# A change to a kernel

A Trainium2 kernel in raw Bass. Each change is traced through the code before it is run; then its result is given, and at the end why.

## The inputs

From the reference program:

~~~python
D_MODEL = 1024
BATCH = 1
SEQ = 512
DEPTH = 2
D_MIX = D_MODEL
A_WIDTH = D_MIX // 2
B_WIDTH = D_MIX - A_WIDTH
A_HEADS = 4
A_HEAD_DIM = A_WIDTH // A_HEADS
CHUNK = 128
B_HEADS = 4
B_VAL_DIM = B_WIDTH // B_HEADS
B_KEY_DIM = B_VAL_DIM // 2
QK_WIDTH = B_HEADS * B_KEY_DIM
GATE_RANK = 16
GATE_NORMALIZER = 16.0
N_IN = 2 * A_WIDTH + 2 * QK_WIDTH + 2 * B_WIDTH + 2 * GATE_RANK
D_FF = 2816
CONV_WIDTH = 3
EPS = 1e-6
kernel_name = "hybrid_gmlp_gla_convffn_encoder"
_drawn_inputs = setup_inputs
def setup_inputs(seed: int = 0) -> dict:
    key = jax.random.key(seed)
    ks = jax.random.split(key, 20)
    f32 = jnp.float32
    nrm = lambda k, shape, scale: jax.random.normal(k, shape, f32) * scale
    return {
        "x": nrm(ks[0], (BATCH, SEQ, D_MODEL), 1.0),
        "g_mix": 1.0 + nrm(ks[1], (DEPTH, D_MODEL), 0.02),
        "w_in": nrm(ks[2], (DEPTH, D_MODEL, N_IN), D_MODEL ** -0.5),
        "w_s": nrm(ks[3], (DEPTH, A_HEADS, CHUNK, CHUNK), CHUNK ** -0.5),
        "b_s": 1.0 + nrm(ks[4], (DEPTH, A_HEADS, CHUNK), 0.1),
        "ln_g": 1.0 + nrm(ks[5], (DEPTH, A_HEADS, A_HEAD_DIM), 0.02),
        "ln_b": nrm(ks[6], (DEPTH, A_HEADS, A_HEAD_DIM), 0.02),
        "w_gate_f": nrm(ks[7], (DEPTH, GATE_RANK, QK_WIDTH), GATE_RANK ** -0.5),
        "b_gate_f": nrm(ks[8], (DEPTH, QK_WIDTH), 0.1),
        "w_gate_b": nrm(ks[9], (DEPTH, GATE_RANK, QK_WIDTH), GATE_RANK ** -0.5),
        "b_gate_b": nrm(ks[10], (DEPTH, QK_WIDTH), 0.1),
        "g_gla": 1.0 + nrm(ks[11], (DEPTH, B_HEADS, B_VAL_DIM), 0.02),
        "w_out": nrm(ks[12], (DEPTH, D_MIX, D_MODEL), D_MIX ** -0.5),
        "g_ffn": 1.0 + nrm(ks[13], (DEPTH, D_MODEL), 0.02),
        "w_up": nrm(ks[14], (DEPTH, D_MODEL, 2 * D_FF), D_MODEL ** -0.5),
        "conv_w": nrm(ks[15], (DEPTH, CONV_WIDTH, 2 * D_FF), CONV_WIDTH ** -0.5),
        "conv_b": nrm(ks[16], (DEPTH, 2 * D_FF), 0.02),
        "w_down": nrm(ks[17], (DEPTH, D_FF, D_MODEL), D_FF ** -0.5),
        "g_final": 1.0 + nrm(ks[18], (D_MODEL,), 0.02),
    }
def setup_inputs(seed=0):
    import zlib
    import numpy as np
    out = dict(_drawn_inputs(seed))
    spreads = {}
    factors = {'ln_g': 4.7,
     'ln_b': 4.745,
     'b_gate_f': 3.6,
     'b_gate_b': 3.343,
     'g_gla': 5.315,
     'g_ffn': 2.988,
     'conv_b': 3.093,
     'g_final': 2.906}
    for name, (base, spread) in spreads.items():
        noise = np.random.default_rng([zlib.crc32(name.encode()), seed]).standard_normal(out[name].shape)
        drawn = base * np.exp(spread * noise) if base else spread * noise
        out[name] = __import__('jax').numpy.asarray(drawn.astype(out[name].dtype))
    for name, factor in factors.items():
        out[name] = (out[name] * factor).astype(out[name].dtype)
    return out
~~~

## The kernel

This version passes the check below. Parts that the changes do not touch are left out, as marked.

~~~python
from contextlib import ExitStack
import concourse.bass as bass
from concourse import mybir
F32 = mybir.dt.float32
F32R = mybir.dt.float32r
U32 = mybir.dt.uint32
ALU = mybir.AluOpType
ACT = mybir.ActivationFunctionType
P = 128
D, S, DEPTH = 1024, 512, 2
KT = D // P
CH = S // P
HEADS, DK = 4, 64
RANK = 16
DFF = 2816
FT = DFF // P
FULL_PARTS = 2
LAST_TILES = FT - FULL_PARTS * KT
EPS = 1e-6
RING = 4
SLAB = KT * P
N_K, N_Q, N_VB, N_VA, N_U, N_G, N_OUT = 0, 2, 4, 8, 12, 16, 20
N_FFN = N_OUT + KT
PART = 3 * KT
N_LAST = N_FFN + FULL_PARTS * PART
NS = N_LAST + 2 * LAST_TILES + KT
assert NS % RING == 0 and N_FFN % RING == 0 and N_LAST % RING == 0 and LAST_TILES % 2 == 0
SIDE = (["rankT", "sum", "spread"] + [f"z{t}" for t in range(4)] + [f"cum{t}" for t in range(4)]
        + [f"tail{c}" for c in range(4)] + ["keys0", "keys1"] + [f"state{s}" for s in range(3)]
        + [f"score_{d}{h}" for h in range(4) for d in "fb"] + [f"o{h}" for h in range(4)]
        + ["mix0", "mix1", "osum", "mix2", "mix3"] + [f"ospread{h}" for h in range(4)]
        + ["ffn_sum", "ffn_spread"])
NSIDE = len(SIDE)
def encoder(nc, xT, slabs, rank_w, gate_w, spatial_w, spatial_b, ln_gb, gains, gla_gain, conv, consts, outT):
    with ExitStack() as ctx:
        def sb(name, shape, dt=F32):
            return ctx.enter_context(nc.sbuf_tensor(name, shape, dt))
        def sem(name):
            return ctx.enter_context(nc.semaphore(name))
# ... lines 40 to 44 left out
        with nc.sbuf_tensor("u", [P, 4 * S], F32) as u:
            pass
        feat2_hi = sb("feat2_hi", [P, 4 * S], F32R)
        with nc.sbuf_tensor("va", [P, 4 * S], F32) as va:
            pass
        feat2_lo = sb("feat2_lo", [P, 4 * S], F32R)
# ... lines 51 to 53 left out
        arena = sb("arena", [P, 23 * S])
        rstdT = sb("rstdT", [P, S])
        ssq = sb("ssq", [P, S])
        rankT = sb("rankT", [2 * RANK + 1, S])
        rank_raw = sb("rank_raw", [P, DEPTH * KT * 2 * RANK])
        RW = KT * 2 * RANK
        rank_hi = sb("rank_hi", [P, RW + P - 2 * RANK], F32R)
        rank_lo = sb("rank_lo", [P, RW + P - 2 * RANK], F32R)
        gate_sb = sb("gate_sb", [2 * RANK + 1, 4 * P])
        spatial_sb = sb("spatial_sb", [P, HEADS * P])
        spatial_b_sb = sb("spatial_b_sb", [P, HEADS * P])
        ln_sb = sb("ln_sb", [P, 2 * HEADS * P])
        gains_sb = sb("gains_sb", [P, (2 * DEPTH + 1) * KT])
        gla_sb = sb("gla_sb", [P, DEPTH * HEADS])
        conv_sb = sb("conv_sb", [P, DEPTH * FT * 8])
        consts_sb = sb("consts_sb", [P, 5 * P])
        ones = sb("ones", [P, P])
        eps = sb("eps", [P, 1])
        std = sb("std", [P, CH])
        rstd = sb("rstd", [P, CH])
# ... lines 74 to 76 left out
        ln_std = sb("ln_std", [P, 16])
        ln_rstd = sb("ln_rstd", [P, 16])
        o_std = sb("o_std", [P, 16])
        o_rstd = sb("o_rstd", [P, 16])
        ident, upto, since, after, before = (consts_sb[:, i * P:(i + 1) * P] for i in range(5))
        def slot(i, n=1):
            return arena[:, i * S:(i + n) * S]
        kT, qT = [slot(0), slot(1)], [slot(2), slot(3)]
        A = [slot(h) for h in range(4)]
# ... lines 86 to 88 left out
        softplus = [slot(12 + t) for t in range(4)]
        qd = [slot(8 + t) for t in range(4)]
        diag = slot(11)
        odiag = [slot(8 + h) for h in range(4)]
        ki = [slot(12 + t) for t in range(4)]
        g = ki
        sq = slot(12)
        vb = [slot(16 + t) for t in range(4)]
        mt = vb
        state = arena[:, 20 * S:23 * S].rearrange("p (s d r e) -> p s d r e", s=3, d=2, r=2)
        YW = S + 2
# ... lines 100 to 102 left out
        acc = [ctx.enter_context(nc.psum_tensor(f"acc{i}", [P, S], F32)) for i in range(RING)]
        side_banks = [ctx.enter_context(nc.psum_tensor(f"side{i}", [P, S], F32)) for i in range(RING)]
        side_at = {name: i for i, name in enumerate(SIDE)}
        def side(name):
            return side_banks[side_at[name] % RING]
        def featT(hi, k):
            if k < 4:
                return (feat_hi if hi else feat_lo)[:, k * S:(k + 1) * S]
            return (feat2_hi if hi else feat2_lo)[:, (k - 4) * S:(k - 3) * S]
        def xg_out(m):
            return slot(12 + m)
        x_loaded = [sem(f"x_loaded{i}") for i in range(4)]
        gains_loaded, vec_loaded, par_loaded = sem("gains_loaded"), sem("vec_loaded"), sem("par_loaded")
        raw_loaded = [sem(f"raw_loaded{i}") for i in range(RING)]
        hi_done, lo_done = sem("hi_done"), sem("lo_done")
        group_used = sem("group_used")
        acc_ready = sem("acc_ready")
        side_ready = sem("side_ready")
        setup_done = sem("setup_done")
        rank_hi_done, rank_lo_done = sem("rank_hi_done"), sem("rank_lo_done")
        xg_hi_done, xg_ready = sem("xg_hi_done"), sem("xg_ready")
        sq_done, ssq_added = sem("sq_done"), sem("ssq_added")
        std_done, rstd_done = sem("std_done"), sem("rstd_done")
        diag_done, rstdT_done = sem("diag_done"), sem("rstdT_done")
# ... lines 127 to 142 left out
        mixed, u_mixed = sem("mixed"), sem("u_mixed")
        o_std_done, o_rstd_done, odiag_done = sem("o_std_done"), sem("o_rstd_done"), sem("odiag_done")
        o_normed, o_gated = sem("o_normed"), sem("o_gated")
        feat_hi_done, feat_ready = sem("feat_hi_done"), sem("feat_ready")
        x_done = sem("x_done")
# ... lines 148 to 152 left out
        NF = KT + FT
        NX = 4 * KT
        NY = 2 * FT
        def on_its_own(eng):
            eng.sem_inc(waits_passed, 1)
        block = ctx.enter_context(nc.Block())
        @block.sync
        def _(sp):
            def load_slab(L, q, j):
                sp.wait_ge(lo_done, L * NS + q * RING + (j + 1))
                sp.dma_start(w_raw[:, j * SLAB:(j + 1) * SLAB],
                             slabs[bass.ds(L * NS + q * RING + j, 1), :, :].rearrange("o p n -> (o p) n")
                             ).then_inc(raw_loaded[j], 16)
            with sp.Fori(0, DEPTH) as L:
                for j in range(RING):
                    load_slab(L, 0, j)
                for dst, src in (
                        (gate_sb[:, :], gate_w[bass.ds(L, 1), :, :].rearrange("o p n -> (o p) n")),
                        (spatial_sb[:, :], spatial_w[bass.ds(L, 1), :, :].rearrange("o p n -> (o p) n")),
                        (spatial_b_sb[:, :], spatial_b[bass.ds(L, 1), :].broadcast_to([P, HEADS * P])),
                        (ln_sb[:, :], ln_gb[bass.ds(L, 1), :].broadcast_to([P, 2 * HEADS * P]))):
                    sp.dma_start(dst, src).then_inc(par_loaded, 16)
                with sp.Fori(1, NS // RING) as q:
                    for j in range(RING):
                        load_slab(L, q, j)
            for m in range(KT):
                sp.wait_ge(final_done, m + 1)
                sp.dma_start(outT[m * P:(m + 1) * P, :], xg_out(m)).then_inc(out_stored, 16)
            sp.wait_ge(out_stored, 16 * KT)
        @block.gpsimd
        def _(pool):
            pool.memset(ones[:, :], 1.0).then_inc(setup_done, 1)
            for part in (rank_hi, rank_lo):
                pool.memset(part[:, RW:RW + P - 2 * RANK].bitcast(F32), 0.0).then_inc(setup_done, 1)
            pool.memset(eps[:, :], EPS).then_inc(lo_done, RING)
            with pool.Fori(0, DEPTH * NS // RING) as q:
                for j in range(RING):
                    w = slice(j * SLAB, (j + 1) * SLAB)
                    pool.wait_ge(hi_done, q * RING + (j + 1))
                    pool.tensor_tensor(w_lo[:, w], w_raw[:, w], w_hi[:, w].bitcast(F32),
                                       ALU.subtract).then_inc(lo_done, 1)
        @block.scalar
        def _(act):
            def split_hi(n, j):
                w = slice(j * SLAB, (j + 1) * SLAB)
                act.activation(w_hi[:, w], w_raw[:, w], ACT.Copy).then_inc(hi_done, 1)
            def split_after(L, n):
                j = n % RING if isinstance(n, int) else None
                split_next(L, n, j)
            def split_next(L, n, j):
                act.wait_ge(raw_loaded[j], 16 * (L * (NS // RING)) + 16 * (n // RING + 2))
                split_hi(n, j)
            def gain_hi(m, r):
                act.activation(xg_hi[:, bass.ds(m * S, S)], x[:, bass.ds(m * S, S)], ACT.Copy,
                               scale=gains_sb[:, bass.ds(r * KT + m, 1)]).then_inc(xg_hi_done, 1)
            def square(m, r):
                act.wait_ge(ssq_added, r * (KT + 1) + m + 1)
                on_its_own(act)
                act.activation(sq, x[:, bass.ds(m * S, S)], ACT.Square).then_inc(sq_done, 1)
            def emit(m, r, x_count):
                act.wait_ge(*x_count)
                on_its_own(act)
                gain_hi(m, r)
                square(m, r)
            def root(L, name, done, count, r_ap, scale, n):
                act.wait_ge(side_ready, count)
                act.activation(r_ap, side(name)[:, 0:n], ACT.Sqrt, bias=eps[:, 0:1], scale=scale).then_inc(done, 1)
            act.dma_start(gains_sb[:, :], gains).then_inc(gains_loaded, 16)
            for c in range(4):
                rows = xT[c * 2 * P:(c + 1) * 2 * P, :].rearrange("(k p) s -> p k s", p=P)
                act.dma_start(x[:, c * 2 * S:(c + 1) * 2 * S].rearrange("p (k s) -> p k s", k=2),
                              rows).then_inc(x_loaded[c], 16)
            act.dma_start(consts_sb[:, :], consts).then_inc(vec_loaded, 16)
            act.dma_start(rank_raw[:, :], rank_w).then_inc(vec_loaded, 16)
            act.dma_start(gla_sb[:, :], gla_gain).then_inc(vec_loaded, 16)
            act.dma_start(conv_sb[:, :], conv).then_inc(vec_loaded, 16)
            act.wait_ge(gains_loaded, 16)
            for m in range(KT):
                act.wait_ge(x_loaded[m // 2], 16)
                gain_hi(m, 0)
                if m % 2 == 0:
                    act.wait_ge(raw_loaded[m // 2], 16)
                    split_hi(m // 2, m // 2)
            for m in range(KT):
                square(m, 0)
            with act.Fori(0, DEPTH) as L:
                def acc_at(n):
                    act.wait_ge(acc_ready, L * NS + n)
                def side_wait(name):
                    act.wait_ge(side_ready, L * NSIDE + (side_at[name] + 1))
                act.wait_ge(vec_loaded, 16 * 4)
                act.activation(rank_hi[:, 0:RW], rank_raw[:, bass.ds(L * RW, RW)],
                               ACT.Copy).then_inc(rank_hi_done, 1)
                acc_at(1)
                split_after(L, 0)
                root(L, "sum", std_done, L * NSIDE + 2, std[:, :], 1.0 / D, CH)
                acc_at(2)
                split_after(L, 1)
                side_wait("spread")
                act.activation(rstdT[:, :], side("spread")[:, :], ACT.Copy).then_inc(rstdT_done, 1)
                acc_at(3)
                split_after(L, 2)
# ... lines 255 to 360 left out
                with act.Fori(0, KT // RING) as q:
                    for j in range(RING):
                        m = q * RING + j
                        act.wait_ge(acc_ready, L * NS + q * RING + (N_OUT + j + 1))
                        act.wait_ge(raw_loaded[j], 16 * (L * (NS // RING)) + 16 * q + 16 * (N_OUT // RING + 2))
                        split_hi(None, j)
                        emit(m, L * 2 + 1, (x_done, L * NX + m + (1 + RING)))
                root(L, "ffn_sum", std_done, L * NSIDE + (side_at["ffn_sum"] + 1), std[:, :], 1.0 / D, CH)
                side_wait("ffn_spread")
                act.activation(rstdT[:, :], side("ffn_spread")[:, :], ACT.Copy).then_inc(rstdT_done, 1)
                def up_quad(slab, tile, feat):
                    for b in range(2):
# ... lines 373 to 389 left out
                def down(slab, step, last):
                    with act.Fori(0, KT // RING) as q:
                        for j in range(RING):
                            m = q * RING + j
                            act.wait_ge(acc_ready, L * NS + slab + q * RING + (j + 1))
                            if not last:
                                act.wait_ge(raw_loaded[j], 16 * (L * (NS // RING)) + 4 * slab + 16 * q + 32)
                                split_hi(None, j)
                            else:
                                with act.If(L * NS + q * RING + (slab + j + RING) < DEPTH * NS):
                                    act.wait_ge(raw_loaded[j], 16 * (L * (NS // RING)) + 4 * slab + 16 * q + 32)
                                    split_hi(None, j)
                                emit(m, L * 2 + 2, (x_done, L * NX + m + (NX - KT + 1 + RING)))
                with act.Fori(0, FULL_PARTS) as part:
                    for half, dst in ((0, feat_hi), (1, feat2_hi)):
                        with act.Fori(0, 2) as q:
                            up_quad(part * PART + q * RING + (N_FFN + half * 8), part * KT + q * 2 + half * 4,
                                    lambda b: dst[:, bass.ds(q * (2 * S) + b * S, S)])
                    down(part * PART + (N_FFN + 2 * KT), None, False)
                for q in range(LAST_TILES // 2):
                    up_quad(N_LAST + q * RING, FULL_PARTS * KT + 2 * q, lambda b: featT(True, 2 * q + b))
                down(N_LAST + 2 * LAST_TILES, None, True)
            root(DEPTH, "sum", std_done, DEPTH * NSIDE + 1, std[:, :], 1.0 / D, CH)
            act.wait_ge(side_ready, DEPTH * NSIDE + 2)
            act.activation(rstdT[:, :], side("spread")[:, :], ACT.Copy).then_inc(rstdT_done, 1)
        @block.vector
        def _(dve):
            def gain_lo(m, r):
                w = bass.ds(m * S, S)
                dve.wait_ge(xg_hi_done, r * KT + m + 1)
                dve.scalar_tensor_tensor(out=xg_lo[:, w], in0=x[:, w], scalar=gains_sb[:, bass.ds(r * KT + m, 1)],
                                         in1=xg_hi[:, w].bitcast(F32), op0=ALU.mult,
                                         op1=ALU.subtract).then_inc(xg_ready, 1)
            def add_square(m, r):
                dve.wait_ge(sq_done, r * KT + m + 1)
                dve.wait_ge(ssq_added, r * (KT + 1) + m + 1)
                dve.tensor_tensor(ssq[:, :], ssq[:, :], sq, ALU.add).then_inc(ssq_added, 1)
            def emit(m, r):
                gain_lo(m, r)
                add_square(m, r)
            def token_scale(r):
                dve.wait_ge(std_done, r + 1)
                dve.reciprocal(rstd[:, :], std[:, :]).then_inc(rstd_done, 1)
                dve.wait_ge(rstd_done, r + 1)
                dve.tensor_tensor(diag.rearrange("p (c i) -> p c i", c=CH),
                                  ident.unsqueeze(1).broadcast_to([P, CH, P]),
                                  rstd[:, :].unsqueeze(2).broadcast_to([P, CH, P]), ALU.mult).then_inc(diag_done, 1)
                dve.memset(ssq[:, :], 0.0).then_inc(ssq_added, 1)
            dve.memset(ssq[:, :], 0.0).then_inc(ssq_added, 1)
            dve.memset(rankT[2 * RANK:2 * RANK + 1, :], 1.0).then_inc(setup_done, 1)
            dve.sem_inc(x_done, RING)
            dve.wait_ge(gains_loaded, 16)
            for m in range(KT):
                gain_lo(m, 0)
            for m in range(KT):
                add_square(m, 0)
            with dve.Fori(0, DEPTH) as L:
                def acc_at(n):
                    dve.wait_ge(acc_ready, L * NS + n)
                def side_wait(name):
                    dve.wait_ge(side_ready, L * NSIDE + (side_at[name] + 1))
                dve.wait_ge(rank_hi_done, L + 1)
                dve.tensor_tensor(rank_lo[:, 0:RW], rank_raw[:, bass.ds(L * RW, RW)],
                                  rank_hi[:, 0:RW].bitcast(F32), ALU.subtract).then_inc(rank_lo_done, 1)
                token_scale(L * 2)
                dve.wait_ge(rstdT_done, L * 2 + 1)
                side_wait("rankT")
                dve.tensor_tensor(rankT[0:2 * RANK, :], side("rankT")[0:2 * RANK, :], rstdT[0:2 * RANK, :],
                                  ALU.mult).then_inc(rankT_done, 1)
                for t in range(2):
                    acc_at(N_K + t + 1)
                    dve.tensor_tensor(kT[t], acc[t][:, :], rstdT[:, :], ALU.mult).then_inc(kT_done, 1)
                for t in range(2):
                    acc_at(N_Q + t + 1)
# ... lines 464 to 550 left out
                def scale_g(h):
                    acc_at(N_G + h + 1)
                    dve.tensor_tensor(g[h], acc[h][:, :], rstdT[:, :], ALU.mult).then_inc(g_lin, 1)
                def mix(h):
                    side_wait(f"mix{h}")
                    dve.tensor_tensor(mt[h].rearrange("p (c i) -> p c i", c=CH),
                                      side(f"mix{h}")[:, :].rearrange("p (c i) -> p c i", c=CH),
                                      spatial_b_sb[:, h * P:(h + 1) * P].unsqueeze(1).broadcast_to([P, CH, P]),
                                      ALU.add).then_inc(mixed, 1)
                    dve.wait_ge(mixed, L * 4 + (h + 1))
                    dve.wait_ge(u_gelu, L * 4 + (h + 1))
                    dve.tensor_tensor(mt[h], mt[h], u[:, h * S:(h + 1) * S], ALU.mult).then_inc(u_mixed, 1)
                def lo_of(src, k):
                    dve.wait_ge(feat_hi_done, L * NF + (k + 1))
                    dve.tensor_tensor(featT(False, k), src, featT(True, k).bitcast(F32),
                                      ALU.subtract).then_inc(feat_ready, 1)
                def diagonal_o(h):
                    dve.tensor_tensor(odiag[h].rearrange("p (c i) -> p c i", c=CH),
                                      ident.unsqueeze(1).broadcast_to([P, CH, P]),
                                      o_rstd[:, h * CH:(h + 1) * CH].unsqueeze(2).broadcast_to([P, CH, P]),
                                      ALU.mult).then_inc(odiag_done, 1)
                def norm_o(h):
                    side_wait(f"ospread{h}")
                    dve.wait_ge(og_done, L * 4 + (h + 1))
                    dve.tensor_tensor(mt[h], A[h], side(f"ospread{h}")[:, :], ALU.mult).then_inc(o_normed, 1)
                    dve.wait_ge(o_normed, L * 4 + (h + 1))
                    dve.wait_ge(g_silu, L * 4 + (h + 1))
                    dve.tensor_tensor(mt[h], mt[h], g[h], ALU.mult).then_inc(o_gated, 1)
# ... lines 579 to 583 left out
                scale_g(1)
                dve.wait_ge(o_std_done, L + 1)
                dve.reciprocal(o_rstd[:, :], o_std[:, :]).then_inc(o_rstd_done, 1)
                dve.wait_ge(o_rstd_done, L + 1)
                for h in range(HEADS):
                    diagonal_o(h)
                mix(2)
                mix(3)
                lo_of(mt[2], 2)
                lo_of(mt[3], 3)
                scale_g(2)
                norm_o(0)
                lo_of(mt[0], 4)
                norm_o(1)
                scale_g(3)
                lo_of(mt[1], 5)
# ... lines 600 to 603 left out
                def add_to_x(n, m, j, count):
                    dve.wait_ge(acc_ready, n + 1)
                    dve.tensor_tensor(x[:, bass.ds(m * S, S)], x[:, bass.ds(m * S, S)], acc[j][:, :],
                                      ALU.add).then_inc(x_done, 1)
                with dve.Fori(0, KT // RING) as q:
                    for j in range(RING):
                        m = q * RING + j
                        add_to_x(L * NS + m + N_OUT, m, j, None)
                        emit(m, L * 2 + 1)
                token_scale(L * 2 + 1)
                for i in range(4):
                    for edge in (0, S + 1):
# ... lines 616 to 655 left out
                with dve.Fori(0, KT // RING) as q:
                    for j in range(RING):
                        m = q * RING + j
                        add_to_x(L * NS + m + (N_LAST + 2 * LAST_TILES), m, j, None)
                        emit(m, L * 2 + 2)
            token_scale(2 * DEPTH)
            dve.wait_ge(rstdT_done, 2 * DEPTH + 1)
            for m in range(KT):
                col = 2 * DEPTH * KT + m
                dve.scalar_tensor_tensor(out=xg_out(m), in0=x[:, m * S:(m + 1) * S],
                                         scalar=gains_sb[:, col:col + 1], in1=rstdT[:, :],
                                         op0=ALU.mult, op1=ALU.mult).then_inc(final_done, 1)
        @block.tensor
        def _(pe):
            def three(out, w_pair, a_pair, first, last):
                (wh, wl), (ah, al) = w_pair, a_pair
                pe.matmul(out, wh, ah, start=first, stop=False)
                pe.matmul(out, wh, al, start=False, stop=False)
                return pe.matmul(out, wl, ah, start=False, stop=last)
            def w_block(j, at, n=P):
                a = j * SLAB + at
                return w_hi[:, a:a + n], w_lo[:, a:a + n]
            def xg(k, a=0, n=S):
                return xg_hi[:, k * S + a:k * S + a + n], xg_lo[:, k * S + a:k * S + a + n]
            def feat(k):
                return featT(True, k), featT(False, k)
            def project(j, source, blocks=KT, ready=None):
                for k in range(blocks):
                    if ready is not None:
                        pe.wait_ge(ready[0], ready[1] + (k + 1))
                    last = three(acc[j][:, :], w_block(j, k * P), source(k), k == 0, k == blocks - 1)
                last.then_inc(acc_ready, 1)
# ... lines 688 to 694 left out
            def token_sums(name, r):
                pe.wait_ge(ssq_added, (r + 1) * (KT + 1))
                for c in range(CH):
                    last = pe.matmul(side(name)[:, c:c + 1], ssq[:, c * P:(c + 1) * P], ones[:, 0:1],
                                     start=True, stop=True)
                last.then_inc(side_ready, 1)
            def spread(name, d):
                pe.matmul(side(name)[:, :], ones[:, :], d, start=True, stop=True).then_inc(side_ready, 1)
            pe.wait_ge(setup_done, 4)
            with pe.Fori(0, DEPTH) as L:
                def slab_wait(n):
                    pe.wait_ge(lo_done, L * NS + (n + 1 + RING))
                slab_wait(0)
                pe.wait_ge(x_done, L * NX + 1)
                project(0, xg, ready=(xg_ready, L * 16))
                pe.wait_ge(rank_lo_done, L + 1)
                for k in range(KT):
                    w = [part[:, k * 2 * RANK:k * 2 * RANK + P] for part in (rank_hi, rank_lo)]
                    last = three(side("rankT")[:, :], w, xg(k), k == 0, k == KT - 1)
                last.then_inc(side_ready, 1)
                token_sums("sum", L * 2)
                slab_wait(1)
                project(1, xg)
                pe.wait_ge(diag_done, L * 2 + 1)
                spread("spread", diag)
                slab_wait(2)
                project(2, xg)
                pe.wait_ge(rankT_done, L + 1)
# ... lines 723 to 743 left out
                def vb_bank(t):
                    return (kT_done, L * 2 + (t + 1)) if t < 2 else (qT_done, L * 2 + (t - 1))
# ... lines 746 to 812 left out
                def mix(h):
                    for c in range(CH):
                        last = pe.matmul(side(f"mix{h}")[:, c * P:(c + 1) * P], va[:, (c * 4 + h) * P:(c * 4 + h + 1) * P],
                                         spatial_sb[:, h * P:(h + 1) * P], start=True, stop=True)
                    last.then_inc(side_ready, 1)
# ... lines 818 to 834 left out
                for h in range(HEADS):
# ... lines 836 to 854 left out
                        mix(3)
                    else:
                        for i in (0, 1) if h == 2 else (2, 3):
                            pe.wait_ge(odiag_done, L * 4 + (i + 1))
                            pe.wait_ge(*((mixed, L * 4 + 2), (o_std_done, L + 1),
                                         (mixed, L * 4 + 3), (mixed, L * 4 + 4))[i])
                            spread(f"ospread{i}", odiag[i])
                with pe.Fori(0, KT // RING) as q:
                    for j in (1, 2, 3):
                        pe.wait_ge(lo_done, L * NS + q * RING + (N_OUT + j + 1 + RING))
                        pe.wait_ge(g_lin, L * 4 + (j + 1))
                        pe.wait_ge(x_done, L * NX + q * (j + 1) + RING)
# ... lines 867 to 888 left out
                def down(slab, x_before, y_before, blocks, feats):
                    with pe.Fori(0, KT // RING) as q:
                        for j in (1, 2, 3):
                            pe.wait_ge(lo_done, L * NS + q * RING + (slab + j + 1 + RING))
                            pe.wait_ge(y_ready, L * NY + (y_before + j + 1))
                            pe.wait_ge(x_done, L * NX + q * (j + 1) + (x_before + RING))
                            if j == 1:
                                project_pair(feat, blocks, (feat_ready, L * NF + feats))
                            else:
                                project(j, feat, blocks)
# ... lines 899 to 908 left out
def kernel(x, g_mix, w_in, w_s, b_s, ln_g, ln_b, w_gate_f, b_gate_f, w_gate_b, b_gate_b,
# ... lines 910 to 918 left out
    def channel_major(w, rows, col):
        t = len(rows) // P
        out = np.zeros((P, SLAB), f32)
        out[:, :t * P] = w[rows.start:rows.stop, col:col + P].reshape(t, P, P).transpose(1, 0, 2).reshape(P, t * P)
        return out
    def token_major(w, s, col):
        return w[2 * s * P:2 * (s + 1) * P, col:col + S].reshape(2, P, S).transpose(1, 0, 2).reshape(P, SLAB)
    A_W = B_W = 512
    QK = HEADS * DK
    U, VA, Q, K, VB, G = 0, A_W, 2 * A_W, 2 * A_W + QK, 2 * A_W + 2 * QK, 2 * A_W + 2 * QK + B_W
    R = G + B_W
# ... lines 930 to 942 left out
            rows = range(tiles.start * P, tiles.stop * P)
            slabs += [channel_major(w_down[l], rows, m * P) for m in range(KT)]
    slabs = np.stack(slabs)
    gate = np.zeros((DEPTH, 2 * RANK + 1, 2 * QK), f32)
    gate[:, :RANK, :QK] = w_gate_f
    gate[:, RANK:2 * RANK, QK:] = w_gate_b
    gate[:, 2 * RANK, :QK] = b_gate_f
    gate[:, 2 * RANK, QK:] = b_gate_b
    gains = np.stack([g_mix[0], g_ffn[0], g_mix[1], g_ffn[1], g_final])
    j, i = np.arange(P)[:, None], np.arange(P)[None, :]
    arrays = {
# ... lines 954 to 968 left out
    args = [nc.dram_tensor(n, a.shape, F32, kind="ExternalInput").ap() for n, a in arrays.items()]
    args.append(nc.dram_tensor("outT", (D, S), F32, kind="ExternalOutput").ap())
# ... lines 971 to 974 left out
~~~

## The check

Each version is built for the chip and then run in the instruction-level simulator with its race detector on. The run must end, and the outputs must be finite and agree with the reference within bounds. A version can fail by a data race, a semaphore race, a deadlock, NaN or inf, wrong values, a read of memory that it has not written, or a refusal by the build. The simulator fills memory that was never written with NaN and refuses most reads of bytes that still belong to an earlier tile.

## Change 1, to the kernel above

~~~diff
--- before.py
+++ after.py
@@ -25,7 +25,7 @@
 N_LAST = N_FFN + FULL_PARTS * PART
 NS = N_LAST + 2 * LAST_TILES + KT
 assert NS % RING == 0 and N_FFN % RING == 0 and N_LAST % RING == 0 and LAST_TILES % 2 == 0
-SIDE = (["rankT", "sum", "spread"] + [f"z{t}" for t in range(4)] + [f"cum{t}" for t in range(4)]
+SIDE = (["sum", "rankT", "spread"] + [f"z{t}" for t in range(4)] + [f"cum{t}" for t in range(4)]
         + [f"tail{c}" for c in range(4)] + ["keys0", "keys1"] + [f"state{s}" for s in range(3)]
         + [f"score_{d}{h}" for h in range(4) for d in "fb"] + [f"o{h}" for h in range(4)]
         + ["mix0", "mix1", "osum", "mix2", "mix3"] + [f"ospread{h}" for h in range(4)]
@@ -54,12 +54,11 @@
         arena = sb("arena", [P, 23 * S])
         rstdT = sb("rstdT", [P, S])
         ssq = sb("ssq", [P, S])
-        rankT = sb("rankT", [2 * RANK + 1, S])
+        rankT = sb("rankT", [4 * RANK + 1, S])
         rank_raw = sb("rank_raw", [P, DEPTH * KT * 2 * RANK])
         RW = KT * 2 * RANK
-        rank_hi = sb("rank_hi", [P, RW + P - 2 * RANK], F32R)
-        rank_lo = sb("rank_lo", [P, RW + P - 2 * RANK], F32R)
-        gate_sb = sb("gate_sb", [2 * RANK + 1, 4 * P])
+        rank_split = sb("rank_split", [P, 2 * RW + P - 4 * RANK], F32R)
+        gate_sb = sb("gate_sb", [4 * RANK + 1, 4 * P])
         spatial_sb = sb("spatial_sb", [P, HEADS * P])
         spatial_b_sb = sb("spatial_b_sb", [P, HEADS * P])
         ln_sb = sb("ln_sb", [P, 2 * HEADS * P])
@@ -67,7 +66,8 @@
         gla_sb = sb("gla_sb", [P, DEPTH * HEADS])
         conv_sb = sb("conv_sb", [P, DEPTH * FT * 8])
         consts_sb = sb("consts_sb", [P, 5 * P])
-        ones = sb("ones", [P, P])
+        ones_r = sb("ones_r", [P, P], F32R)
+        ones = ones_r[:, :].bitcast(F32)
         eps = sb("eps", [P, 1])
         std = sb("std", [P, CH])
         rstd = sb("rstd", [P, CH])
@@ -78,6 +78,7 @@
         ln_rstd = sb("ln_rstd", [P, 16])
         o_std = sb("o_std", [P, 16])
         o_rstd = sb("o_rstd", [P, 16])
+        o_rstd_parts = sb("o_rstd_parts", [P, 2 * 16], F32R)
         ident, upto, since, after, before = (consts_sb[:, i * P:(i + 1) * P] for i in range(5))
         def slot(i, n=1):
             return arena[:, i * S:(i + n) * S]
@@ -89,10 +90,10 @@
         softplus = [slot(12 + t) for t in range(4)]
         qd = [slot(8 + t) for t in range(4)]
         diag = slot(11)
-        odiag = [slot(8 + h) for h in range(4)]
+        odiag = [[part[:, h * S:(h + 1) * S] for h in range(4)] for part in (feat2_hi, feat2_lo)]
         ki = [slot(12 + t) for t in range(4)]
         g = ki
-        sq = slot(12)
+        sq = [slot(12 + i) for i in range(8)]
         vb = [slot(16 + t) for t in range(4)]
         mt = vb
         state = arena[:, 20 * S:23 * S].rearrange("p (s d r e) -> p s d r e", s=3, d=2, r=2)
@@ -109,16 +110,21 @@
             if k < 4:
                 return (feat_hi if hi else feat_lo)[:, k * S:(k + 1) * S]
             return (feat2_hi if hi else feat2_lo)[:, (k - 4) * S:(k - 3) * S]
+        def rank_part(lo):
+            return rank_split[:, 0:2 * RW].rearrange("p (k two r) -> p k two r", k=KT, two=2)[:, :, lo, :]
+        def rank_of(L):
+            return rank_raw[:, bass.ds(L * RW, RW)].rearrange("p (k r) -> p k r", k=KT)
         def xg_out(m):
             return slot(12 + m)
         x_loaded = [sem(f"x_loaded{i}") for i in range(4)]
-        gains_loaded, vec_loaded, par_loaded = sem("gains_loaded"), sem("vec_loaded"), sem("par_loaded")
+        gains_loaded, par_loaded = sem("gains_loaded"), sem("par_loaded")
+        rank_loaded, vec_loaded = sem("rank_loaded"), sem("vec_loaded")
         raw_loaded = [sem(f"raw_loaded{i}") for i in range(RING)]
         hi_done, lo_done = sem("hi_done"), sem("lo_done")
         group_used = sem("group_used")
         acc_ready = sem("acc_ready")
         side_ready = sem("side_ready")
-        setup_done = sem("setup_done")
+        ones_set, setup_done = sem("ones_set"), sem("setup_done")
         rank_hi_done, rank_lo_done = sem("rank_hi_done"), sem("rank_lo_done")
         xg_hi_done, xg_ready = sem("xg_hi_done"), sem("xg_ready")
         sq_done, ssq_added = sem("sq_done"), sem("ssq_added")
@@ -166,6 +172,11 @@
             with sp.Fori(0, DEPTH) as L:
                 for j in range(RING):
                     load_slab(L, 0, j)
+                with sp.If(L < 1):
+                    sp.dma_start(rank_raw[:, :], rank_w).then_inc(rank_loaded, 16)
+                    sp.dma_start(consts_sb[:, :], consts).then_inc(vec_loaded, 16)
+                    sp.dma_start(gla_sb[:, :], gla_gain).then_inc(vec_loaded, 16)
+                    sp.dma_start(conv_sb[:, :], conv).then_inc(vec_loaded, 16)
                 for dst, src in (
                         (gate_sb[:, :], gate_w[bass.ds(L, 1), :, :].rearrange("o p n -> (o p) n")),
                         (spatial_sb[:, :], spatial_w[bass.ds(L, 1), :, :].rearrange("o p n -> (o p) n")),
@@ -181,9 +192,8 @@
             sp.wait_ge(out_stored, 16 * KT)
         @block.gpsimd
         def _(pool):
-            pool.memset(ones[:, :], 1.0).then_inc(setup_done, 1)
-            for part in (rank_hi, rank_lo):
-                pool.memset(part[:, RW:RW + P - 2 * RANK].bitcast(F32), 0.0).then_inc(setup_done, 1)
+            pool.memset(ones, 1.0).then_inc(ones_set, 1)
+            pool.memset(rank_split[:, 2 * RW:2 * RW + P - 4 * RANK].bitcast(F32), 0.0).then_inc(setup_done, 1)
             pool.memset(eps[:, :], EPS).then_inc(lo_done, RING)
             with pool.Fori(0, DEPTH * NS // RING) as q:
                 for j in range(RING):
@@ -205,15 +215,18 @@
             def gain_hi(m, r):
                 act.activation(xg_hi[:, bass.ds(m * S, S)], x[:, bass.ds(m * S, S)], ACT.Copy,
                                scale=gains_sb[:, bass.ds(r * KT + m, 1)]).then_inc(xg_hi_done, 1)
-            def square(m, r):
-                act.wait_ge(ssq_added, r * (KT + 1) + m + 1)
-                on_its_own(act)
-                act.activation(sq, x[:, bass.ds(m * S, S)], ACT.Square).then_inc(sq_done, 1)
-            def emit(m, r, x_count):
+            def square(m, r, buffer):
+                act.activation(sq[buffer], x[:, bass.ds(m * S, S)], ACT.Square).then_inc(sq_done, 1)
+            def emit(m, j, r, x_count, square_first):
                 act.wait_ge(*x_count)
                 on_its_own(act)
-                gain_hi(m, r)
-                square(m, r)
+                for step in ("square", "gain") if square_first else ("gain", "square"):
+                    if step == "gain":
+                        gain_hi(m, r)
+                    else:
+                        act.wait_ge(ssq_added, r * (KT + 1) + m)
+                        on_its_own(act)
+                        square(m, r, j % 2)
             def root(L, name, done, count, r_ap, scale, n):
                 act.wait_ge(side_ready, count)
                 act.activation(r_ap, side(name)[:, 0:n], ACT.Sqrt, bias=eps[:, 0:1], scale=scale).then_inc(done, 1)
@@ -222,32 +235,30 @@
                 rows = xT[c * 2 * P:(c + 1) * 2 * P, :].rearrange("(k p) s -> p k s", p=P)
                 act.dma_start(x[:, c * 2 * S:(c + 1) * 2 * S].rearrange("p (k s) -> p k s", k=2),
                               rows).then_inc(x_loaded[c], 16)
-            act.dma_start(consts_sb[:, :], consts).then_inc(vec_loaded, 16)
-            act.dma_start(rank_raw[:, :], rank_w).then_inc(vec_loaded, 16)
-            act.dma_start(gla_sb[:, :], gla_gain).then_inc(vec_loaded, 16)
-            act.dma_start(conv_sb[:, :], conv).then_inc(vec_loaded, 16)
+            act.wait_ge(ones_set, 1)
+            act.activation(std[:, 0:1], ones[:, 0:1], ACT.Copy)
             act.wait_ge(gains_loaded, 16)
-            for m in range(KT):
-                act.wait_ge(x_loaded[m // 2], 16)
-                gain_hi(m, 0)
-                if m % 2 == 0:
-                    act.wait_ge(raw_loaded[m // 2], 16)
-                    split_hi(m // 2, m // 2)
-            for m in range(KT):
-                square(m, 0)
+            for c in range(4):
+                act.wait_ge(x_loaded[c], 16)
+                gain_hi(2 * c, 0)
+                gain_hi(2 * c + 1, 0)
+                act.wait_ge(raw_loaded[c], 16)
+                split_hi(c, c)
+                if c % 2 == 1:
+                    for m in range(2 * c - 2, 2 * c + 2):
+                        square(m, 0, m)
             with act.Fori(0, DEPTH) as L:
                 def acc_at(n):
                     act.wait_ge(acc_ready, L * NS + n)
                 def side_wait(name):
                     act.wait_ge(side_ready, L * NSIDE + (side_at[name] + 1))
-                act.wait_ge(vec_loaded, 16 * 4)
-                act.activation(rank_hi[:, 0:RW], rank_raw[:, bass.ds(L * RW, RW)],
-                               ACT.Copy).then_inc(rank_hi_done, 1)
+                act.wait_ge(rank_loaded, 16)
+                act.activation(rank_part(0), rank_of(L), ACT.Copy).then_inc(rank_hi_done, 1)
                 acc_at(1)
                 split_after(L, 0)
-                root(L, "sum", std_done, L * NSIDE + 2, std[:, :], 1.0 / D, CH)
                 acc_at(2)
                 split_after(L, 1)
+                root(L, "sum", std_done, L * NSIDE + 1, std[:, :], 1.0 / D, CH)
                 side_wait("spread")
                 act.activation(rstdT[:, :], side("spread")[:, :], ACT.Copy).then_inc(rstdT_done, 1)
                 acc_at(3)
@@ -364,7 +375,7 @@
                         act.wait_ge(acc_ready, L * NS + q * RING + (N_OUT + j + 1))
                         act.wait_ge(raw_loaded[j], 16 * (L * (NS // RING)) + 16 * q + 16 * (N_OUT // RING + 2))
                         split_hi(None, j)
-                        emit(m, L * 2 + 1, (x_done, L * NX + m + (1 + RING)))
+                        emit(m, j, L * 2 + 1, (x_done, L * NX + m + (1 + RING)), False)
                 root(L, "ffn_sum", std_done, L * NSIDE + (side_at["ffn_sum"] + 1), std[:, :], 1.0 / D, CH)
                 side_wait("ffn_spread")
                 act.activation(rstdT[:, :], side("ffn_spread")[:, :], ACT.Copy).then_inc(rstdT_done, 1)
@@ -399,7 +410,7 @@
                                 with act.If(L * NS + q * RING + (slab + j + RING) < DEPTH * NS):
                                     act.wait_ge(raw_loaded[j], 16 * (L * (NS // RING)) + 4 * slab + 16 * q + 32)
                                     split_hi(None, j)
-                                emit(m, L * 2 + 2, (x_done, L * NX + m + (NX - KT + 1 + RING)))
+                                emit(m, j, L * 2 + 2, (x_done, L * NX + m + (NX - KT + 1 + RING)), True)
                 with act.Fori(0, FULL_PARTS) as part:
                     for half, dst in ((0, feat_hi), (1, feat2_hi)):
                         with act.Fori(0, 2) as q:
@@ -408,10 +419,9 @@
                     down(part * PART + (N_FFN + 2 * KT), None, False)
                 for q in range(LAST_TILES // 2):
                     up_quad(N_LAST + q * RING, FULL_PARTS * KT + 2 * q, lambda b: featT(True, 2 * q + b))
+                act.activation(ln_std[:, 0:1], ones[:, 0:1], ACT.Sqrt)
                 down(N_LAST + 2 * LAST_TILES, None, True)
             root(DEPTH, "sum", std_done, DEPTH * NSIDE + 1, std[:, :], 1.0 / D, CH)
-            act.wait_ge(side_ready, DEPTH * NSIDE + 2)
-            act.activation(rstdT[:, :], side("spread")[:, :], ACT.Copy).then_inc(rstdT_done, 1)
         @block.vector
         def _(dve):
             def gain_lo(m, r):
@@ -420,13 +430,10 @@
                 dve.scalar_tensor_tensor(out=xg_lo[:, w], in0=x[:, w], scalar=gains_sb[:, bass.ds(r * KT + m, 1)],
                                          in1=xg_hi[:, w].bitcast(F32), op0=ALU.mult,
                                          op1=ALU.subtract).then_inc(xg_ready, 1)
-            def add_square(m, r):
+            def add_square(m, r, buffer):
                 dve.wait_ge(sq_done, r * KT + m + 1)
                 dve.wait_ge(ssq_added, r * (KT + 1) + m + 1)
-                dve.tensor_tensor(ssq[:, :], ssq[:, :], sq, ALU.add).then_inc(ssq_added, 1)
-            def emit(m, r):
-                gain_lo(m, r)
-                add_square(m, r)
+                dve.tensor_tensor(ssq[:, :], ssq[:, :], sq[buffer], ALU.add).then_inc(ssq_added, 1)
             def token_scale(r):
                 dve.wait_ge(std_done, r + 1)
                 dve.reciprocal(rstd[:, :], std[:, :]).then_inc(rstd_done, 1)
@@ -436,25 +443,27 @@
                                   rstd[:, :].unsqueeze(2).broadcast_to([P, CH, P]), ALU.mult).then_inc(diag_done, 1)
                 dve.memset(ssq[:, :], 0.0).then_inc(ssq_added, 1)
             dve.memset(ssq[:, :], 0.0).then_inc(ssq_added, 1)
-            dve.memset(rankT[2 * RANK:2 * RANK + 1, :], 1.0).then_inc(setup_done, 1)
+            dve.memset(rankT[4 * RANK:4 * RANK + 1, :], 1.0).then_inc(setup_done, 1)
             dve.sem_inc(x_done, RING)
             dve.wait_ge(gains_loaded, 16)
-            for m in range(KT):
-                gain_lo(m, 0)
-            for m in range(KT):
-                add_square(m, 0)
+            for half in (range(0, KT // 2), range(KT // 2, KT)):
+                for m in half:
+                    gain_lo(m, 0)
+                for m in half:
+                    add_square(m, 0, m)
             with dve.Fori(0, DEPTH) as L:
                 def acc_at(n):
                     dve.wait_ge(acc_ready, L * NS + n)
                 def side_wait(name):
                     dve.wait_ge(side_ready, L * NSIDE + (side_at[name] + 1))
                 dve.wait_ge(rank_hi_done, L + 1)
-                dve.tensor_tensor(rank_lo[:, 0:RW], rank_raw[:, bass.ds(L * RW, RW)],
-                                  rank_hi[:, 0:RW].bitcast(F32), ALU.subtract).then_inc(rank_lo_done, 1)
+                dve.tensor_tensor(rank_part(1), rank_of(L), rank_part(0).bitcast(F32),
+                                  ALU.subtract).then_inc(rank_lo_done, 1)
+                dve.wait_ge(vec_loaded, 3 * 16)
                 token_scale(L * 2)
                 dve.wait_ge(rstdT_done, L * 2 + 1)
                 side_wait("rankT")
-                dve.tensor_tensor(rankT[0:2 * RANK, :], side("rankT")[0:2 * RANK, :], rstdT[0:2 * RANK, :],
+                dve.tensor_tensor(rankT[0:4 * RANK, :], side("rankT")[0:4 * RANK, :], rstdT[0:4 * RANK, :],
                                   ALU.mult).then_inc(rankT_done, 1)
                 for t in range(2):
                     acc_at(N_K + t + 1)
@@ -565,10 +574,12 @@
                     dve.tensor_tensor(featT(False, k), src, featT(True, k).bitcast(F32),
                                       ALU.subtract).then_inc(feat_ready, 1)
                 def diagonal_o(h):
-                    dve.tensor_tensor(odiag[h].rearrange("p (c i) -> p c i", c=CH),
-                                      ident.unsqueeze(1).broadcast_to([P, CH, P]),
-                                      o_rstd[:, h * CH:(h + 1) * CH].unsqueeze(2).broadcast_to([P, CH, P]),
-                                      ALU.mult).then_inc(odiag_done, 1)
+                    for part in range(2):
+                        a = part * 16 + h * CH
+                        dve.tensor_tensor(odiag[part][h].rearrange("p (c i) -> p c i", c=CH),
+                                          ident.unsqueeze(1).broadcast_to([P, CH, P]),
+                                          o_rstd_parts[:, a:a + CH].bitcast(F32).unsqueeze(2)
+                                          .broadcast_to([P, CH, P]), ALU.mult).then_inc(odiag_done, 1)
                 def norm_o(h):
                     side_wait(f"ospread{h}")
                     dve.wait_ge(og_done, L * 4 + (h + 1))
@@ -584,15 +595,23 @@
                 scale_g(1)
                 dve.wait_ge(o_std_done, L + 1)
                 dve.reciprocal(o_rstd[:, :], o_std[:, :]).then_inc(o_rstd_done, 1)
-                dve.wait_ge(o_rstd_done, L + 1)
-                for h in range(HEADS):
-                    diagonal_o(h)
+                dve.wait_ge(o_rstd_done, L * 3 + 1)
+                dve.tensor_copy(o_rstd_parts[:, 0:16], o_rstd[:, :]).then_inc(o_rstd_done, 1)
+                dve.wait_ge(o_rstd_done, L * 3 + 2)
+                dve.tensor_tensor(o_rstd_parts[:, 16:32], o_rstd[:, :], o_rstd_parts[:, 0:16].bitcast(F32),
+                                  ALU.subtract).then_inc(o_rstd_done, 1)
+                dve.wait_ge(o_rstd_done, L * 3 + 3)
                 mix(2)
                 mix(3)
+                dve.wait_ge(u_mixed, L * 4 + 4)
+                diagonal_o(0)
+                diagonal_o(1)
                 lo_of(mt[2], 2)
-                lo_of(mt[3], 3)
                 scale_g(2)
                 norm_o(0)
+                diagonal_o(2)
+                diagonal_o(3)
+                lo_of(mt[3], 3)
                 lo_of(mt[0], 4)
                 norm_o(1)
                 scale_g(3)
@@ -609,7 +628,8 @@
                     for j in range(RING):
                         m = q * RING + j
                         add_to_x(L * NS + m + N_OUT, m, j, None)
-                        emit(m, L * 2 + 1)
+                        gain_lo(m, L * 2 + 1)
+                        add_square(m, L * 2 + 1, j % 2)
                 token_scale(L * 2 + 1)
                 for i in range(4):
                     for edge in (0, S + 1):
@@ -657,13 +677,14 @@
                     for j in range(RING):
                         m = q * RING + j
                         add_to_x(L * NS + m + (N_LAST + 2 * LAST_TILES), m, j, None)
-                        emit(m, L * 2 + 2)
+                        add_square(m, L * 2 + 2, j % 2)
+                        gain_lo(m, L * 2 + 2)
             token_scale(2 * DEPTH)
-            dve.wait_ge(rstdT_done, 2 * DEPTH + 1)
+            dve.wait_ge(side_ready, DEPTH * NSIDE + 2)
             for m in range(KT):
                 col = 2 * DEPTH * KT + m
                 dve.scalar_tensor_tensor(out=xg_out(m), in0=x[:, m * S:(m + 1) * S],
-                                         scalar=gains_sb[:, col:col + 1], in1=rstdT[:, :],
+                                         scalar=gains_sb[:, col:col + 1], in1=side("spread")[:, :],
                                          op0=ALU.mult, op1=ALU.mult).then_inc(final_done, 1)
         @block.tensor
         def _(pe):
@@ -700,21 +721,38 @@
                 last.then_inc(side_ready, 1)
             def spread(name, d):
                 pe.matmul(side(name)[:, :], ones[:, :], d, start=True, stop=True).then_inc(side_ready, 1)
-            pe.wait_ge(setup_done, 4)
+            pe.wait_ge(ones_set, 1)
+            pe.wait_ge(setup_done, 2)
             with pe.Fori(0, DEPTH) as L:
                 def slab_wait(n):
                     pe.wait_ge(lo_done, L * NS + (n + 1 + RING))
-                slab_wait(0)
-                pe.wait_ge(x_done, L * NX + 1)
-                project(0, xg, ready=(xg_ready, L * 16))
+                for tiles in ((0, 1, 2, 3), (4, 5), (6,), (7,)):
+                    for j in range(2):
+                        if tiles[0] == 0:
+                            pe.wait_ge(hi_done, L * NS + (j + 1))
+                            pe.wait_ge(x_done, L * NX + (j + 1))
+                        for k in tiles:
+                            if j == 0:
+                                pe.wait_ge(xg_ready, L * 16 + (k + 1))
+                            w = w_block(j, k * P)[0]
+                            pe.matmul(acc[j][:, :], w, xg(k)[0], start=(k == 0), stop=False)
+                            pe.matmul(acc[j][:, :], w, xg(k)[1], start=False, stop=False)
+                    for j in range(2):
+                        if tiles[0] == 0:
+                            slab_wait(j)
+                        for k in tiles:
+                            last = pe.matmul(acc[j][:, :], w_block(j, k * P)[1], xg(k)[0],
+                                             start=False, stop=(k == KT - 1))
+                        if tiles[-1] == KT - 1:
+                            last.then_inc(acc_ready, 1)
                 pe.wait_ge(rank_lo_done, L + 1)
                 for k in range(KT):
-                    w = [part[:, k * 2 * RANK:k * 2 * RANK + P] for part in (rank_hi, rank_lo)]
-                    last = three(side("rankT")[:, :], w, xg(k), k == 0, k == KT - 1)
+                    if k == 3:
+                        token_sums("sum", L * 2)
+                    for part in range(2):
+                        last = pe.matmul(side("rankT")[:, :], rank_split[:, k * 4 * RANK:k * 4 * RANK + P],
+                                         xg(k)[part], start=(k == 0 and part == 0), stop=(k == KT - 1 and part == 1))
                 last.then_inc(side_ready, 1)
-                token_sums("sum", L * 2)
-                slab_wait(1)
-                project(1, xg)
                 pe.wait_ge(diag_done, L * 2 + 1)
                 spread("spread", diag)
                 slab_wait(2)
@@ -855,10 +893,13 @@
                         mix(3)
                     else:
                         for i in (0, 1) if h == 2 else (2, 3):
-                            pe.wait_ge(odiag_done, L * 4 + (i + 1))
+                            pe.wait_ge(odiag_done, L * 8 + 2 * (i + 1))
                             pe.wait_ge(*((mixed, L * 4 + 2), (o_std_done, L + 1),
                                          (mixed, L * 4 + 3), (mixed, L * 4 + 4))[i])
-                            spread(f"ospread{i}", odiag[i])
+                            for part in range(2):
+                                last = pe.matmul(side(f"ospread{i}")[:, :], ones_r[:, :], odiag[part][i],
+                                                 start=(part == 0), stop=(part == 1))
+                            last.then_inc(side_ready, 1)
                 with pe.Fori(0, KT // RING) as q:
                     for j in (1, 2, 3):
                         pe.wait_ge(lo_done, L * NS + q * RING + (N_OUT + j + 1 + RING))
@@ -943,11 +984,12 @@
             rows = range(tiles.start * P, tiles.stop * P)
             slabs += [channel_major(w_down[l], rows, m * P) for m in range(KT)]
     slabs = np.stack(slabs)
-    gate = np.zeros((DEPTH, 2 * RANK + 1, 2 * QK), f32)
-    gate[:, :RANK, :QK] = w_gate_f
-    gate[:, RANK:2 * RANK, QK:] = w_gate_b
-    gate[:, 2 * RANK, :QK] = b_gate_f
-    gate[:, 2 * RANK, QK:] = b_gate_b
+    gate = np.zeros((DEPTH, 4 * RANK + 1, 2 * QK), f32)
+    for rows in (0, 2 * RANK):
+        gate[:, rows:rows + RANK, :QK] = w_gate_f
+        gate[:, rows + RANK:rows + 2 * RANK, QK:] = w_gate_b
+    gate[:, 4 * RANK, :QK] = b_gate_f
+    gate[:, 4 * RANK, QK:] = b_gate_b
     gains = np.stack([g_mix[0], g_ffn[0], g_mix[1], g_ffn[1], g_final])
     j, i = np.arange(P)[:, None], np.arange(P)[None, :]
     arrays = {
~~~

### Trace

1. The hunks, in order.
 - `SIDE`: "sum" becomes index 0, "rankT" index 1.
 - Buffers: `rankT` and `gate_sb` get 65 rows; `rank_split` replaces `rank_hi`/`rank_lo`; `ones_r` is F32R with an F32 view; `o_rstd_parts` is new.
 - `odiag` moves to `feat2_hi`/`feat2_lo`; `sq` becomes slots 12 to 19.
 - Semaphores: `rank_loaded` and `ones_set` are new.
 - SP: four DMAs under `sp.If(L < 1)`. Pool: memsets.
 - ACT: `square`/`emit`, prologue, two dummy activations, `root` order, last `rstdT` copy removed.
 - DVE: `add_square`, prologue halves, rank split, rstd split, `diagonal_o` order, final read of PSUM.
 - PE: slabs 0 and 1 interleaved, one rank group with "sum" inside it, two-part ospread. Host: `gate`.

2. Side banks. `NSIDE` is 3+4+4+4+2+3+8+4+5+4+2 = 43. "sum" uses bank 0, "rankT" bank 1, "spread" bank 2. Does the swap break reuse? z1 (index 4, bank 0) follows the ACT read of "sum": that read gives `std_done`, then `diag_done`, which PE awaits before "spread". z2 (index 5, bank 1) follows `rankT_done`, awaited by PE. In the next layer, bank 0 last held ospread3 (index 40, read by DVE in `norm_o(3)`) and bank 1 ffn_sum (index 41, read by ACT before the FFN). Both readers finish ahead of the final `x_done` values. `root` waits `L*43+1`, which is "sum", signalled at k=3 before rankT's increment. Counts agree.

3. The "sum" matmuls inside the open rankT group: does `start=True` clear rankT's bits? The Trainium skill's PSUM page limits the clear to the 2 KiB bank holding the output. Bank 0 is not bank 1, so the partial sum survives, and ACT reading bank 0 while PE writes bank 1 is no collision.

4. Rank shapes. `RW` = 256, `rank_split` width 512+128-64 = 576. k=0 reads 0:128, k=3 192:320, k=7 448:576. The pad 512:576 is zeroed under `setup_done`; PE waits 2, one from Pool and one from DVE's row 64. Columns per block are 32 hi, 32 lo, so rows 0:32 and 32:64 hold the two products, and the host repeats the gate weights at rows 0 and 32 with the bias at row 64. The z matmul sums them. Its lines are left out, but both operands grew together. SBUF changes by 2304+128-2816 bytes, a reduction.

5. PE's opening. For j=0, L=0: `hi_done >= 1`, `x_done >= 1` (prefilled to 4). For L=1, `x_done >= 33` and 34: bank 0 was last read by the m=4 add, which brings the count to 4+24+5 = 33, and bank 1 by m=5, giving 34. The low part waits `slab_wait(j)`, i.e. `lo_done` 5 and 6 in L=0. `xg_ready` is awaited per k in the j=0 pass; j=1 follows on the same queue. Only k=0 starts, only k=7 stops, and `acc_ready` rises for slab 0, then slab 1. Separate banks keep the groups apart.

6. Can ACT block PE there? ACT does `acc_at(1)`, split slab 4, `acc_at(2)`, split slab 5, then `root`. Slab 4's load needs `lo_done >= 5`, slab 0's subtraction, which depends only on ACT's earlier split. PE needs `std_done` only after both `acc_ready` increments. No cycle.

7. `ssq_added`: one memset plus eight adds per round, 9. ACT now waits `r*9+m`. For m=2 that is memset plus one add: add 0 done, buffer 0 free. For m=7, six adds, so add 5 has released buffer 1. m=0 waits `r*9`, all earlier adds. `j % 2` equals `m % 2` since RING is 4. The prologue has eight separate buffers, so needs no wait. PE's `(r+1)*9` still means all eight adds.

8. Slot 13 is a new square target. After the out projection it held g[1], read in `norm_o(1)` before feature 5, hence before the `x_done` ACT awaits. In the last down step, whatever FFN lines (left out) hold there feeds features finished before `acc_ready`. In the prologue, later writers of slots 12 to 19 come after "sum". The final `xg_out` writes come after `side_ready` 88, itself after every add.

9. `emit` orders: with `square_first`, ACT does square then gain and DVE `add_square` then `gain_lo`; otherwise both reverse. No circular wait.

10. Does `odiag` overwrite live bytes? `feat2_hi` reuses u's address, `feat2_lo` va's. `diagonal_o(0)` follows `dve.wait_ge(u_mixed, L * 4 + 4)`, so all four reads of u are done. `mix(3)` first waits for side "mix3", so PE's last read of va is complete. Features 4 to 7 later land on the same slices: feature 4 waits for `mt[0]` gated, which follows `norm_o(0)`, which waits ospread0. Slices 1 to 3 pair the same way with ospread1 to 3.

11. Order of `diagonal_o`. PE waits `odiag_done` 2 and 4 for i=0, 1; DVE gives 4 before `scale_g(2)`. It waits 6 and 8 for i=2, 3, issued after `norm_o(0)`, which needs ospread0 from PE's earlier trip h=2. Layer 1 adds 8. Lines of PE's h loop are left out; printed ones show no cycle. Delaying `lo_of(mt[3],3)` keeps `feat_ready` in order 2, 3, 4.

12. rstd split: `o_rstd_done` rises three per layer, awaited at `L*3+1`, +2, +3, so each same-engine read is guarded. F32R operands of the ospread matmul are written as F32R by DVE; `ones_r` gets exact 1.0 through the F32 view.

13. Removed loads and waits. `rank_raw` is guarded by `rank_loaded` 16; constants, gla and conv by DVE's wait for 48, three DMAs of 16. ACT and PE reach their uses after `diag_done`, raised after that wait. SP's loads start on `lo_done` prefilled by eps. The `If` runs once.

14. The dummy activations write `std` and `ln_std` columns with no increment. Readers of `std` come after `root`'s rewrite, and earlier `ln_std` readers finished long before through the feature chain. `ones` is set by `ones_set`.

15. Final scale: in0 SBUF, in1 PSUM, one PSUM tensor input, legal for VectorE. The wait `DEPTH*43+2` is "spread"'s final signal.

16. No fault stands. The riskiest access is `odiag` over u and va; `dve.wait_ge(u_mixed, L * 4 + 4)` after `mix(3)` closes it. The forecast is a pass, with left-out orderings as the residue.

Verdict before the run: it passes the check (chance of passing: 82 in 100).

### Result

The version passed the check.

## Why change 1 passed

A near version failed with a semaphore race:

~~~text
SemaphoreRace: Activation (I-219) waits for semaphore $117 setup_done >= 1, which can be met by Pool (I-183) (incremented it to 1) and also by DVE (I-1672) (incremented it to 3): on hardware the wait may pass after either.
~~~

From that version to this one:

~~~diff
--- before.py
+++ after.py
@@ -125,5 +125,5 @@
         acc_ready = sem("acc_ready")
         side_ready = sem("side_ready")
-        setup_done = sem("setup_done")
+        ones_set, setup_done = sem("ones_set"), sem("setup_done")
         rank_hi_done, rank_lo_done = sem("rank_hi_done"), sem("rank_lo_done")
         xg_hi_done, xg_ready = sem("xg_hi_done"), sem("xg_ready")
@@ -193,5 +193,5 @@
         @block.gpsimd
         def _(pool):
-            pool.memset(ones, 1.0).then_inc(setup_done, 1)
+            pool.memset(ones, 1.0).then_inc(ones_set, 1)
             pool.memset(rank_split[:, 2 * RW:2 * RW + P - 4 * RANK].bitcast(F32), 0.0).then_inc(setup_done, 1)
             pool.memset(eps[:, :], EPS).then_inc(lo_done, RING)
@@ -236,5 +236,5 @@
                 act.dma_start(x[:, c * 2 * S:(c + 1) * 2 * S].rearrange("p (k s) -> p k s", k=2),
                               rows).then_inc(x_loaded[c], 16)
-            act.wait_ge(setup_done, 1)
+            act.wait_ge(ones_set, 1)
             act.activation(std[:, 0:1], ones[:, 0:1], ACT.Copy)
             act.wait_ge(gains_loaded, 16)
@@ -722,5 +722,6 @@
             def spread(name, d):
                 pe.matmul(side(name)[:, :], ones[:, :], d, start=True, stop=True).then_inc(side_ready, 1)
-            pe.wait_ge(setup_done, 3)
+            pe.wait_ge(ones_set, 1)
+            pe.wait_ge(setup_done, 2)
             with pe.Fori(0, DEPTH) as L:
                 def slab_wait(n):
~~~

The place most easily broken is the new early read of `ones`: `act.activation(std[:, 0:1], ones[:, 0:1], ACT.Copy)` runs in ACT's prologue, where nothing else orders it after Pool's memset.

In the near version ACT waited `setup_done >= 1`. That semaphore took three increments: two from Pool (`ones`, the `rank_split` pad) and one from DVE (the `rankT` row of ones). The message names both: Pool's I-183 raised it to 1, DVE's I-1672 to 3. Nothing orders the two engines, so DVE's increment could arrive first and ACT could read `ones` unset. The deciding rule is that an increment the wait does not count, but that could meet it in place of one it counts, must be ordered after the wait or after the increments it counts; the message shows DVE's increment to be neither.

In the passing version `pool.memset(ones, 1.0).then_inc(ones_set, 1)` is the only increment of `ones_set`, so `act.wait_ge(ones_set, 1)` has one meaning. `setup_done` keeps two increments, and PE's `pe.wait_ge(setup_done, 2)` needs both, so their order cannot matter. The near PE wait of 3, like the old kernel's single wait of 4, also needed every increment; only ACT's partial count was ambiguous.

The copied column of `std` is rewritten by `root` before `dve.reciprocal` reads it, so a stale value there would not reach the output; not run on a chip.

The trace in hindsight. The forecast was right. The nearest steps are 4, which counts the two `setup_done` increments, one from Pool and one from DVE, and 14, "`ones` is set by `ones_set`". Neither asks whether a count on a shared semaphore could be met by another engine's increment, which is the risk the near run shows.

Steps 4, 8, 10, 11, 13 and 14 lean partly on left-out lines: the z matmuls, FFN buffers, the ACT side of the features, PE's head loop, constant uses and the readers of `ln_std`. The pass settles those for the simulator, and says nothing about the chip.

To carry over. When a change adds an early wait for fewer than all increments of a semaphore that several engines raise, check whether another engine's increment can meet that count before the intended one; a wait for every increment, or a semaphore with one producer, leaves no such choice.
